# Modulation bias moved from accumulator seeding to a transposed column table, and a finer first split of the FFN1 stages

A Trainium2 kernel in Tile, reviewed for correctness before it was run.

## The reference

~~~python
import jax, jax.numpy as jnp
from jax import lax
import numpy as np
D_MODEL = 2048
BATCH = 1
SEQ = 256
DEPTH = 1
HEAD_DIM = 128
ATTN_WIDTH = D_MODEL // 2
ATTN_HEADS = ATTN_WIDTH // HEAD_DIM
CONV_WIDTH = D_MODEL - ATTN_WIDTH
CONV_GROUPS = CONV_WIDTH // HEAD_DIM
MIX_WIDTH = ATTN_WIDTH + CONV_WIDTH
IN_WIDTH = 3 * ATTN_WIDTH + 2 * CONV_WIDTH
DILATED_PATTERNS = ((128, 1), (512, 4), (2048, 16))
CONV_KERNEL = 31
D_FF = 5632
ROPE_THETA = 10000.0
NORM_EPS = 1e-6
N_MOD = 9
MASK_VALUE = -1e30
kernel_name = "hybrid_dilated_attn_conformer_conv_macaron"
def rms_norm(x, g):
    xf = x.astype(jnp.float32)
    y = xf * lax.rsqrt(jnp.mean(xf * xf, axis=-1, keepdims=True) + NORM_EPS)
    return (y * g.astype(jnp.float32)).astype(x.dtype)
def layer_norm(x, g, b):
    xf = x.astype(jnp.float32)
    mu = jnp.mean(xf, axis=-1, keepdims=True)
    xc = xf - mu
    y = xc * lax.rsqrt(jnp.mean(xc * xc, axis=-1, keepdims=True) + NORM_EPS)
    return (y * g.astype(jnp.float32) + b.astype(jnp.float32)).astype(x.dtype)
def modulate(h, shift, scale):
    return h * (1.0 + scale[:, None, :]) + shift[:, None, :]
def rope(t, pos):
    half = HEAD_DIM // 2
    inv_freq = ROPE_THETA ** (-jnp.arange(half, dtype=jnp.float32) / half)
    ang = pos.astype(jnp.float32)[:, None] * inv_freq[None, :]
    cos = jnp.cos(ang)[None, :, None, :]
    sin = jnp.sin(ang)[None, :, None, :]
    tf = t.astype(jnp.float32)
    t1, t2 = tf[..., :half], tf[..., half:]
    return jnp.concatenate([t1 * cos - t2 * sin, t2 * cos + t1 * sin], axis=-1).astype(t.dtype)
def dilated_window_attention(q, k, v, dilation, n_side):
    B, S, H, Dh = q.shape
    L = S // dilation
    blk = n_side
    nb = -(-L // blk)
    Lp = nb * blk
    def to_classes(t):
        return t.reshape(B, L, dilation, H, Dh).transpose(0, 2, 3, 1, 4)
    qc = jnp.pad(to_classes(q), ((0, 0), (0, 0), (0, 0), (0, Lp - L), (0, 0)))
    qb = qc.reshape(B, dilation, H, nb, blk, Dh)
    def key_blocks(t):
        tp = jnp.pad(to_classes(t), ((0, 0), (0, 0), (0, 0), (blk, Lp - L + blk), (0, 0)))
        tb = tp.reshape(B, dilation, H, nb + 2, blk, Dh)
        return jnp.concatenate([tb[:, :, :, :-2], tb[:, :, :, 1:-1], tb[:, :, :, 2:]], axis=4)
    kb = key_blocks(k)
    vb = key_blocks(v)
    m_q = jnp.arange(nb)[:, None] * blk + jnp.arange(blk)[None, :]
    m_k = jnp.arange(nb)[:, None] * blk - blk + jnp.arange(3 * blk)[None, :]
    rel = m_k[:, None, :] - m_q[:, :, None]
    valid = (jnp.abs(rel) <= n_side) & (m_k[:, None, :] >= 0) & (m_k[:, None, :] < L)
    s = jnp.einsum('bdhnqe,bdhnke->bdhnqk', qb, kb,
                   preferred_element_type=jnp.float32) * (Dh ** -0.5)
    s = jnp.where(valid, s, MASK_VALUE)
    lse = jax.nn.logsumexp(s, axis=-1)
    p = jnp.exp(s - lse[..., None])
    o = jnp.einsum('bdhnqk,bdhnke->bdhnqe', p, vb.astype(jnp.float32))
    o = o.reshape(B, dilation, H, Lp, Dh)[:, :, :, :L]
    o = o.transpose(0, 3, 1, 2, 4).reshape(B, S, H, Dh)
    lse = lse.reshape(B, dilation, H, Lp)[..., :L]
    lse = lse.transpose(0, 3, 1, 2).reshape(B, S, H)
    return o, lse
def swiglu(h, w_gate, w_up, w_down):
    return (jax.nn.silu(h @ w_gate) * (h @ w_up)) @ w_down
def setup_inputs(seed: int = 0) -> dict:
    key = jax.random.key(seed)
    ks = jax.random.split(key, 32)
    f32 = jnp.float32
    def nrm(k, shape, fan_in):
        return jax.random.normal(k, shape, f32) * (fan_in ** -0.5)
    def gain(k, n):
        return 1.0 + 0.01 * jax.random.normal(k, (DEPTH, n), f32)
    def small(k, n):
        return 0.01 * jax.random.normal(k, (DEPTH, n), f32)
    return {
        "x": jax.random.normal(ks[0], (BATCH, SEQ, D_MODEL), f32),
        "c": jax.random.normal(ks[1], (BATCH, D_MODEL), f32),
        "w_ada": nrm(ks[2], (DEPTH, D_MODEL, N_MOD * D_MODEL), D_MODEL),
        "b_ada": small(ks[3], N_MOD * D_MODEL),
        "ffn1_pre_g": gain(ks[4], D_MODEL),
        "ffn1_w_gate": nrm(ks[5], (DEPTH, D_MODEL, D_FF), D_MODEL),
        "ffn1_w_up": nrm(ks[6], (DEPTH, D_MODEL, D_FF), D_MODEL),
        "ffn1_w_down": nrm(ks[7], (DEPTH, D_FF, D_MODEL), D_FF),
        "ffn1_post_g": gain(ks[8], D_MODEL),
        "mix_pre_g": gain(ks[9], D_MODEL),
        "w_in": nrm(ks[10], (DEPTH, D_MODEL, IN_WIDTH), D_MODEL),
        "conv_w": nrm(ks[11], (DEPTH, CONV_KERNEL, CONV_WIDTH), CONV_KERNEL),
        "conv_b": small(ks[12], CONV_WIDTH),
        "conv_ln_g": gain(ks[13], CONV_WIDTH),
        "conv_ln_b": small(ks[14], CONV_WIDTH),
        "attn_out_g": gain(ks[15], ATTN_WIDTH),
        "conv_out_g": gain(ks[16], CONV_WIDTH),
        "w_out": nrm(ks[17], (DEPTH, MIX_WIDTH, D_MODEL), MIX_WIDTH),
        "mix_post_g": gain(ks[18], D_MODEL),
        "ffn2_pre_g": gain(ks[19], D_MODEL),
        "ffn2_w_gate": nrm(ks[20], (DEPTH, D_MODEL, D_FF), D_MODEL),
        "ffn2_w_up": nrm(ks[21], (DEPTH, D_MODEL, D_FF), D_MODEL),
        "ffn2_w_down": nrm(ks[22], (DEPTH, D_FF, D_MODEL), D_FF),
        "ffn2_post_g": gain(ks[23], D_MODEL),
    }
def reference(x, c, w_ada, b_ada, ffn1_pre_g, ffn1_w_gate, ffn1_w_up, ffn1_w_down,
              ffn1_post_g, mix_pre_g, w_in, conv_w, conv_b, conv_ln_g, conv_ln_b,
              attn_out_g, conv_out_g, w_out, mix_post_g, ffn2_pre_g, ffn2_w_gate,
              ffn2_w_up, ffn2_w_down, ffn2_post_g):
    B, S, D = x.shape
    pos = jnp.arange(S, dtype=jnp.int32)
    c_act = jax.nn.silu(c)
    for l in range(DEPTH):
        mod = c_act @ w_ada[l] + b_ada[l]
        (sh1, sc1, g1, sh2, sc2, g2, sh3, sc3, g3) = jnp.split(mod, N_MOD, axis=-1)
        h = modulate(rms_norm(x, ffn1_pre_g[l]), sh1, sc1)
        f = swiglu(h, ffn1_w_gate[l], ffn1_w_up[l], ffn1_w_down[l])
        x = x + 0.5 * g1[:, None, :] * rms_norm(f, ffn1_post_g[l])
        h = modulate(rms_norm(x, mix_pre_g[l]), sh2, sc2)
        proj = h @ w_in[l]
        q, k, v, c_val, c_gate = jnp.split(
            proj, [ATTN_WIDTH, 2 * ATTN_WIDTH, 3 * ATTN_WIDTH, 3 * ATTN_WIDTH + CONV_WIDTH],
            axis=-1)
        q = rope(q.reshape(B, S, ATTN_HEADS, HEAD_DIM), pos)
        k = rope(k.reshape(B, S, ATTN_HEADS, HEAD_DIM), pos)
        v = v.reshape(B, S, ATTN_HEADS, HEAD_DIM)
        outs, lses = [], []
        for window, dilation in DILATED_PATTERNS:
            o_i, lse_i = dilated_window_attention(q, k, v, dilation, window // (2 * dilation))
            outs.append(o_i)
            lses.append(lse_i)
        wts = jax.nn.softmax(jnp.stack(lses, axis=0), axis=0)
        attn = jnp.einsum('pbsh,pbshe->bshe', wts, jnp.stack(outs, axis=0))
        attn = attn.reshape(B, S, ATTN_WIDTH).astype(x.dtype)
        u = c_val * jax.nn.sigmoid(c_gate)
        u = lax.conv_general_dilated(
            u, conv_w[l][:, None, :].astype(u.dtype), window_strides=(1,),
            padding=[((CONV_KERNEL - 1) // 2, (CONV_KERNEL - 1) // 2)],
            dimension_numbers=('NWC', 'WIO', 'NWC'),
            feature_group_count=CONV_WIDTH) + conv_b[l]
        u = jax.nn.silu(layer_norm(u, conv_ln_g[l], conv_ln_b[l]))
        merged = jnp.concatenate([rms_norm(attn, attn_out_g[l]),
                                  rms_norm(u, conv_out_g[l])], axis=-1) @ w_out[l]
        x = x + g2[:, None, :] * rms_norm(merged, mix_post_g[l])
        h = modulate(rms_norm(x, ffn2_pre_g[l]), sh3, sc3)
        f = swiglu(h, ffn2_w_gate[l], ffn2_w_up[l], ffn2_w_down[l])
        x = x + 0.5 * g3[:, None, :] * rms_norm(f, ffn2_post_g[l])
    return x
_first_inputs = setup_inputs
def setup_inputs(seed=0):
    import zlib
    import numpy as np
    out = dict(_first_inputs(seed))
    spreads = {}
    factors = {'b_ada': 4.024,
     'ffn1_pre_g': 8.0,
     'ffn1_post_g': 8.0,
     'mix_pre_g': 8.0,
     'conv_b': 53.798,
     'conv_ln_g': 64.0,
     'conv_ln_b': 64.0,
     'attn_out_g': 64.0,
     'conv_out_g': 64.0,
     'mix_post_g': 47.539,
     'ffn2_pre_g': 64.0,
     'ffn2_post_g': 64.0}
    for name, (base, spread) in spreads.items():
        noise = np.random.default_rng([zlib.crc32(name.encode()), seed]).standard_normal(out[name].shape)
        drawn = base * np.exp(spread * noise) if base else spread * noise
        out[name] = __import__('jax').numpy.asarray(drawn.astype(out[name].dtype))
    for name, factor in factors.items():
        out[name] = (out[name] * factor).astype(out[name].dtype)
    return out
_narrow_inputs = setup_inputs
def setup_inputs(seed=0):
    out = dict(_narrow_inputs(seed))
    wider = {'conv_ln_g': 7.63,
     'conv_ln_b': 8.08,
     'attn_out_g': 7.93,
     'conv_out_g': 7.96,
     'mix_post_g': 5.54,
     'ffn2_pre_g': 7.74,
     'ffn2_post_g': 11.78}
    for name, times in wider.items():
        mean = out[name].mean()
        out[name] = (mean + times * (out[name] - mean)).astype(out[name].dtype)
    return out
_drawn_inputs = setup_inputs
def setup_inputs(seed=0):
    import zlib
    import numpy as np
    out = dict(_drawn_inputs(seed))
    spreads = {}
    factors = {}
    for name, (base, spread) in spreads.items():
        noise = np.random.default_rng([zlib.crc32(name.encode()), seed]).standard_normal(out[name].shape)
        drawn = base * np.exp(spread * noise) if base else spread * noise
        out[name] = __import__('jax').numpy.asarray(drawn.astype(out[name].dtype))
    for name, factor in factors.items():
        out[name] = (out[name] * factor).astype(out[name].dtype)
    return out
~~~

## The kernel before

This version passed the check below.

~~~python
from contextlib import ExitStack
import numpy as np
import concourse.bass as bass
import concourse.tile as tile
from concourse import mybir
from concourse._compat import with_exitstack
F32 = mybir.dt.float32
F32R = mybir.dt.float32r
AF = mybir.ActivationFunctionType
ALU = mybir.AluOpType
AX = mybir.AxisListType
PSUM = bass.MemoryType.PSUM
P = 128
D = 2048
S = 256
NT = S // P
F = 5632
NK = D // P
BLK = 512
HD = 128
HEADS = 8
HB = 4
AW = 1024
CW = 1024
NCT = CW // P
TAPS = 31
PAD = TAPS // 2
EPS = 1e-6
CH = 2
MW = 1024
HEAD = 4
TAIL = 4
JF = 4
CRATE = 1.8
LRATE = 0.72
MRATE = 0.8
RD = 2
AD = 2
UD = 1
RAW = 7
HILO = 4
SLOT = 4 * (S + 2 * PAD)
STAGES1 = ((0, 4), (4, 8), (8, 12), (12, 16))
STAGES2 = ((0, 4), (4, 10), (10, 16))
@with_exitstack
def encoder_layer(ctx, tc, a, consts, out):
    nc = tc.nc
    keep = ctx.enter_context(tc.tile_pool(name="keep", bufs=1))
    wpool = ctx.enter_context(tc.tile_pool(name="wpool", bufs=HILO))
    mpool = ctx.enter_context(tc.tile_pool(name="mpool", bufs=2))
    work = ctx.enter_context(tc.tile_pool(name="work", bufs=1))
    psum = ctx.enter_context(tc.tile_pool(name="psum", bufs=3 * NT, space=PSUM))
    tpsum = ctx.enter_context(tc.tile_pool(name="tpsum", bufs=2, space=PSUM))
    def f32(t):
        return t.bitcast(F32)
    def tr_ps(name):
        return tpsum.tile([P, 512], F32, tag="tr", name=name)
    def mm_ps(name):
        return [psum.tile([P, BLK], F32, tag="mm", name=f"{name}_t{t}") for t in range(NT)]
    def small(name, n, dt=F32):
        return work.tile([P, n], dt, tag="small", bufs=12, name=name)
    def junk(name):
        return work.tile([P, BLK], F32, tag="junk", name=name)
    lanes = []
    def lane(gen, rate):
        entry = [gen, rate, 0.0]
        lanes.append(entry)
        return entry
    def step(entry):
        try:
            next(entry[0])
        except StopIteration:
            lanes.remove(entry)
    later = []
    def defer(chunks, fn):
        later.append([chunks, fn])
    def tick():
        for entry in list(later):
            entry[0] -= 1
            if entry[0] <= 0:
                later.remove(entry)
                entry[1]()
        for entry in list(lanes):
            entry[2] += entry[1]
            while entry[2] >= 1.0 and entry in lanes:
                entry[2] -= 1.0
                step(entry)
    def drain(entry):
        while entry in lanes:
            step(entry)
    def drain_all():
        for entry in list(lanes):
            drain(entry)
    ident = keep.tile([P, P], F32, name="ident")
    crow = work.tile([NK, P], F32, tag="rows", name="crow")
    nc.scalar.dma_start(crow, a["c"].rearrange("o (j p) -> (o j) p", p=P))
    nc.scalar.dma_start(ident, consts["ident"])
    ones = keep.tile([P, P], F32, name="ones")
    nc.vector.memset(ones, 1.0)
    mhalf = keep.tile([P, 1], F32, name="mhalf")
    nc.vector.memset(mhalf, -0.5)
    cact = keep.tile([P, NK], F32, name="cact")
    ps = tr_ps("ps_c")
    nc.tensor.transpose(ps[:, :NK], crow, ident[:NK, :NK])
    nc.scalar.activation(cact, ps[:, :NK], AF.Silu)
    pcols = {}
    def load_cols(names, i):
        rows = work.tile([P, P], F32, tag="rows", name=f"rows{i}")
        at = 0
        for name in names:
            n = a[name].shape[1] // P
            nc.gpsimd.dma_start(rows[at:at + n, :], a[name].rearrange("o (j p) -> (o j) p", p=P))
            pcols[name] = (at, n, i)
            at += n
        prm = keep.tile([P, sum(a[n].shape[1] for n in names) // P], F32, name=f"prm{i}")
        ps = tr_ps(f"ps_prm{i}")
        nc.tensor.transpose(ps[:, :at], rows[:at, :], ident[:at, :at])
        nc.scalar.copy(prm[:, :at], ps[:, :at])
        pcols[i] = prm
    def pcol(name, j=None):
        o, n, i = pcols[name]
        prm = pcols[i]
        return prm[:, o:o + n] if j is None else prm[:, o + j:o + j + 1]
    x = keep.tile([P, NT, D], F32, name="x")
    w_ada = a["w_ada"]
    b_ada = a["b_ada"]
    def mod_sum(vs, c0, n):
        both = mpool.tile([P, MW], F32, tag="acc", name=f"acc{vs[0]}_{c0}")
        nc.gpsimd.memset(both, 0.0)
        accs = []
        for m, v in enumerate(vs):
            n0 = v * D + c0
            acc = both[:, m * n:(m + 1) * n]
            nc.gpsimd.dma_start(acc[0:1, :], b_ada[0:1, n0:n0 + n])
            accs.append(acc)
        kt = CH * BLK // n
        for j0 in range(0, NK, kt):
            ws = []
            for v in vs:
                n0 = v * D + c0
                raw = wpool.tile([P, CH, BLK], F32, tag="raw", bufs=RAW, name=f"ada{v}_{c0}_{j0}")
                w = raw.rearrange("p a b -> p (a b)").rearrange("p (j n) -> p j n", n=n)
                nc.sync.dma_start(w, w_ada[j0 * P:(j0 + kt) * P, n0:n0 + n].rearrange(
                    "(j p) n -> p j n", p=P))
                ws.append(w)
            for j in range(kt):
                for w, acc in zip(ws, accs):
                    nc.vector.scalar_tensor_tensor(acc, w[:, j, :], cact[:, j0 + j:j0 + j + 1], acc,
                                                   op0=ALU.mult, op1=ALU.add)
            for v in vs:
                yield
        return accs
    def mod_cols(vs, dsts, c0, n):
        accs = yield from mod_sum(vs, c0, n)
        for v, dst, acc in zip(vs, dsts, accs):
            for m in range(0, n, BLK):
                nj = min(BLK, n - m) // P
                ps = tr_ps(f"psc{v}_{c0 + m}")
                for j in range(nj):
                    nc.tensor.transpose(ps[:, j * P:(j + 1) * P], acc[:, m + j * P:m + (j + 1) * P],
                                        ident)
                jk = junk(f"jc{v}_{c0 + m}")
                for j in range(nj):
                    d = (c0 + m) // P + j
                    nc.scalar.activation(jk[:, :P], ps[:, j * P:(j + 1) * P], AF.Copy,
                                         accum_out=dst[:, d:d + 1])
    def affine_tiles(i):
        return (keep.tile([P, NK], F32, name=f"A{i}"), keep.tile([P, NK], F32, name=f"B{i}"))
    def mod_affine(vsh, vsc, gname, A, B, c0, n):
        if 2 * n <= MW:
            yield from mod_cols((vsc, vsh), (A, B), c0, n)
        else:
            yield from mod_cols((vsc,), (A,), c0, n)
            yield from mod_cols((vsh,), (B,), c0, n)
        j0, j1 = c0 // P, (c0 + n) // P
        nc.vector.scalar_tensor_tensor(A[:, j0:j1], A[:, j0:j1], 1.0, pcol(gname)[:, j0:j1],
                                       op0=ALU.add, op1=ALU.mult)
    def mod_gate(v, gname, factor, gc):
        for c0 in range(0, D, MW):
            yield from mod_cols((v,), (gc,), c0, MW)
        nc.vector.scalar_tensor_tensor(gc, gc, factor, pcol(gname), op0=ALU.mult, op1=ALU.mult)
    def gate_tile(gc, i):
        G = [slot(f"a{p}4", [P, NT, BLK], f"G{i}{p}") for p in "hl"]
        for n in range(0, D, BLK):
            ps = tr_ps(f"psg{i}_{n}")
            for j in range(BLK // P):
                g = gc[:, n // P + j:n // P + j + 1]
                nc.tensor.matmul(ps[:, j * P:(j + 1) * P], g.to_broadcast([P, P]), ident,
                                 start=True, stop=True)
            nc.scalar.copy(G[n // MW][:, n % MW // BLK, :], ps)
        return G
    def slot(tag, shape, name, dt=F32):
        n = int(np.prod(shape[1:]))
        t = work.tile([P, SLOT if tag in ("ah5", "al5") else 4 * S], dt, tag=tag, name=name)[:, :n]
        if len(shape) == 3:
            t = t.rearrange("p (a b) -> p a b", b=shape[2])
        elif len(shape) == 4:
            t = t.rearrange("p (a b c) -> p a b c", b=shape[2], c=shape[3])
        return t
    class Parts:
        def __init__(self, base, tag, slots):
            self.base, self.tag, self.hi, self.lo = base, tag, [], []
            for i in slots:
                self.add(i)
        def add(self, i):
            self.put(len(self.hi), f"{self.tag}h{i}", f"{self.tag}l{i}")
        def put(self, n, hi, lo):
            for parts, tag, p in ((self.hi, hi, "h"), (self.lo, lo, "l")):
                parts.extend([None] * (n + 1 - len(parts)))
                parts[n] = slot(tag, [P, 4, S], f"{self.base}{p}{n}", F32R)
        def h(self, k, n=1):
            return self.hi[k // 4][:, k % 4:k % 4 + n, :]
        def l(self, k, n=1):
            return self.lo[k // 4][:, k % 4:k % 4 + n, :]
    def wchunk(w, r0, kt, cols, name):
        raw = wpool.tile([P, CH, BLK], F32, tag="raw", bufs=RAW, name=f"raw_{name}")
        hi = wpool.tile([P, CH, BLK], F32R, tag="hi", name=f"hi_{name}")
        lo = wpool.tile([P, CH, BLK], F32R, tag="lo", name=f"lo_{name}")
        r, h, l = raw[:, :kt, :], hi[:, :kt, :], lo[:, :kt, :]
        n = BLK // len(cols)
        for m, n0 in enumerate(cols):
            nc.sync.dma_start(r[:, :, m * n:(m + 1) * n],
                              w[r0:r0 + kt * P, n0:n0 + n].rearrange("(j p) n -> p j n", p=P))
        nc.scalar.copy(h, r)
        nc.vector.tensor_tensor(l, r, f32(h), op=ALU.subtract)
        return h, l
    class Group:
        def __init__(self, ps, xT, w, k0, nk, n0, name, first=True, last=True, kx=0):
            self.ps, self.xT, self.w, self.k0, self.nk, self.name = ps, xT, w, k0, nk, name
            self.cols = n0 if isinstance(n0, tuple) else (n0,)
            self.first, self.last, self.kx = first, last, kx
            self.chunks = -(-nk // CH)
        def load(self, c):
            kt = min(CH, self.nk - c * CH)
            return wchunk(self.w, (self.k0 + c * CH) * P, kt, self.cols, f"{self.name}_{c}")
        def products(self, c, t, hl):
            ts = slice(t * P, (t + 1) * P)
            o = self.ps[t]
            for j in range(min(CH, self.nk - c * CH)):
                k = c * CH + j
                xh = self.xT.h(self.kx + k)[:, 0, ts]
                xl = self.xT.l(self.kx + k)[:, 0, ts]
                h, l = hl[0][:, j, :], hl[1][:, j, :]
                nc.tensor.matmul(o, xh, h, start=self.first and k == 0, stop=False)
                nc.tensor.matmul(o, xh, l, start=False, stop=False)
                nc.tensor.matmul(o, xl, h, start=False, stop=self.last and k == self.nk - 1)
    def in_step(work):
        hls = [g.load(c) for g, c in work]
        for t in range(NT):
            for (g, c), hl in zip(work, hls):
                g.products(c, t, hl)
        for _ in work:
            tick()
    def group(*args, head=0, tail=0, **kw):
        g = Group(*args, **kw)
        head = min(head, g.chunks - tail)
        mid = range(head, g.chunks - tail)
        for cs in (range(head), *([c] for c in mid), range(g.chunks - tail, g.chunks)):
            in_step([(g, c) for c in cs])
    def square_sum(src, dst, name):
        nc.scalar.activation(junk(name)[:, :src.shape[-1]], src, AF.Square, accum_out=dst)
    def rstd_parts(ssp, n, name, act=False):
        k = ssp.shape[-1]
        ms, r = small(f"s_{name}", 1), small(name, 1)
        if act:
            nc.scalar.activation(junk(f"j_{name}")[:, :k], ssp, AF.Copy, scale=1.0 / n, bias=EPS / k,
                                 accum_out=ms)
        else:
            nc.vector.tensor_reduce(ms, ssp, axis=AX.X, op=ALU.add)
            nc.vector.tensor_scalar(ms, ms, 1.0 / n, EPS, op0=ALU.mult, op1=ALU.add)
        nc.gpsimd.tensor_tensor(r, ms, mhalf, op=ALU.pow)
        return r
    def diag_of(r, name, act=False):
        d = work.tile([P, P], F32, tag="diag", bufs=2, name=name)
        if act:
            nc.scalar.activation(d, ident, AF.Copy, scale=r)
        else:
            nc.vector.tensor_scalar(d, ident, r, None, op0=ALU.mult)
        return d
    def split_to(dst, k, n, src, ts=slice(0, S)):
        hi, lo = dst.h(k, n)[:, :, ts], dst.l(k, n)[:, :, ts]
        nc.scalar.copy(hi, src)
        nc.vector.tensor_tensor(lo, src, f32(hi), op=ALU.subtract)
    def pre_norm(hT, dg, A, B, j0, j1, i, t0=0, t1=NT):
        n = (t1 - t0) * P
        for j in range(j0, j1, 2):
            ps = tr_ps(f"pst{i}_{j}_{t0}")
            hf = work.tile([P, 2, S], F32, tag="hf", bufs=2, name=f"hf{i}_{j}_{t0}")
            h = hf[:, :, :n]
            for jj in range(2):
                o = ps[:, jj * S:jj * S + n]
                for t in range(t0, t1):
                    nc.tensor.matmul(o[:, (t - t0) * P:(t - t0 + 1) * P],
                                     x[:, t, (j + jj) * P:(j + jj + 1) * P], dg[t],
                                     start=True, stop=True)
                nc.scalar.activation(h[:, jj, :], o, AF.Identity,
                                     bias=B[:, j + jj:j + jj + 1], scale=A[:, j + jj:j + jj + 1])
            split_to(hT, j, 2, h, slice(t0 * P, t1 * P))
    def transposed(src, ps, n=2):
        for jj in range(n):
            for t in range(NT):
                nc.tensor.transpose(ps[:, jj * S + t * P:jj * S + (t + 1) * P],
                                    src[:, t, jj * P:(jj + 1) * P], ident)
        return ps.rearrange("p (j s) -> p j s", s=S)
    def post_block(f, ssp, G, t, db):
        square_sum(f[db][:, t, :], ssp[:, t * 4 + db:t * 4 + db + 1], "jp")
        nc.vector.tensor_tensor(f[db][:, t, :], f[db][:, t, :], G[db // 2][:, db % 2, :],
                                op=ALU.mult)
    def f_tiles(i, tags=("fs0", "fs1", "fs2", "fs3")):
        return [slot(tag, [P, NT, BLK], f"f{i}_{db}") for db, tag in enumerate(tags)]
    def post_rstd(ssp, i, t):
        return rstd_parts(ssp[:, t * 4:(t + 1) * 4], D, f"pr{i}_{t}")
    def post_add(f, r, i, t):
        sx = small(f"sx{i}_{t}", 4)
        for db in range(4):
            xs = x[:, t, db * BLK:(db + 1) * BLK]
            nc.vector.scalar_tensor_tensor(xs, f[db][:, t, :], r, xs, op0=ALU.mult, op1=ALU.add)
            square_sum(xs, sx[:, db:db + 1], "jx")
        return diag_of(rstd_parts(sx, D, f"r{i}_{t}"), f"dg{i}_{t}")
    def next_norm(f, ssp, A, B, j1, i):
        hT = Parts(f"h{i}", "h", range(4))
        jh = min(HEAD * CH, j1)
        dg = [post_add(f, post_rstd(ssp, i, 0), i, 0)]
        pre_norm(hT, dg, A, B, 0, JF, i, 0, 1)
        dg.append(post_add(f, post_rstd(ssp, i, 1), i, 1))
        pre_norm(hT, dg, A, B, JF, jh, i, 0, 1)
        pre_norm(hT, dg, A, B, 0, jh, i, 1, 2)
        pre_norm(hT, dg, A, B, jh, j1, i)
        return hT, dg
    def act_out(aT, i, gs, pu, name):
        k0 = 4 * len(aT.hi)
        ac = work.tile([P, NT, BLK], F32, tag="ac", name=f"ac{name}")
        for t in range(NT):
            nc.vector.tensor_tensor(ac[:, t, :], pu[t], gs[:, t, :], op=ALU.mult)
        def turn(q):
            src = transposed(ac[:, :, q * 256:(q + 1) * 256], tr_ps(f"pa{name}_{q}"))
            split_to(aT, k0 + 2 * q, 2, src)
        aT.add(i)
        defer(AD, lambda: turn(0))
        defer(AD + 1, lambda: turn(1))
    def gs_tile(name):
        return work.tile([P, NT, BLK], F32, tag="gs", name=f"gs{name}")
    def ffn_up(aT, slot_i, hT, wg, wu, b, i):
        pg = mm_ps(f"pg{i}_{b}")
        group(pg, hT, wg, 0, NK, b * BLK, f"g{i}_{b}")
        gs = gs_tile(f"{i}_{b}")
        for t in range(NT):
            nc.scalar.activation(gs[:, t, :], pg[t], AF.Silu)
        pu = mm_ps(f"pu{i}_{b}")
        group(pu, hT, wu, 0, NK, b * BLK, f"u{i}_{b}")
        act_out(aT, slot_i, gs, pu, f"{i}_{b}")
    def ffn_down(f, aT, wd, ba, bb, th, G, ssp, i):
        for db in range(4):
            pd = mm_ps(f"pd{i}_{th}_{db}")
            group(pd, aT, wd, ba * 4, (bb - ba) * 4, db * BLK, f"d{i}_{th}_{db}",
                  tail=TAIL if th == 1 and db == 3 else 0)
            for t in range(NT):
                if th == 0:
                    nc.scalar.copy(f[db][:, t, :], pd[t])
                else:
                    nc.vector.tensor_tensor(f[db][:, t, :], pd[t], f[db][:, t, :], op=ALU.add)
                if th == 1:
                    post_block(f, ssp, G, t, db)
    ROUNDS = ((0, 6, (0, 1, 2, 3, 4, 5)), (6, 11, (0, 1, 2, 3, 5)))
    def ffn_start(hT, wg, wu, i, stages, mods_of, norm_of, last_lane, begin=None):
        nb = ROUNDS[0][1]
        aT = Parts(f"a{i}_0", "a", ())
        sums = {}
        for b in range(nb):
            for n, w in enumerate("gu"):
                sums[w, b] = slot(f"a{'hl'[n]}{b}" if b < 4 else f"fs{2 * (b - 4) + n}",
                                  [P, NT, BLK], f"sum{w}{i}_{b}")
        def open_group(w, b, s, ka, kb, ps, first=True, last=True):
            wt = wg if w == "g" else wu
            return Group(ps, hT, wt, ka, kb - ka, b * BLK, f"{w}{i}_{b}_{s}_{ka}", kx=ka,
                         first=first, last=last)
        def run(g):
            for c in range(g.chunks):
                in_step([(g, c)])
        order = [(w, b) for b in range(nb) for w in "gu"]
        for s, (k0, k1) in enumerate(stages):
            begun, ahead = {}, 0
            if s == 0 and begin:
                begun, ahead = begin(open_group, run, order)
            nxt = None
            if s + 1 < len(stages):
                nxt = lane(mods_of(s + 1), 4 * (stages[s + 1][1] - k1) / (nb * (k1 - k0) - 2 - ahead))
            else:
                lane(*last_lane)
            for w, b in order:
                if nxt is not None and (w, b) == order[-1]:
                    drain(nxt)
                    norm_of(s + 1)
                ps, ka = begun.get((w, b), (None, k0))
                if ps is None:
                    ps = mm_ps(f"p{w}{i}_{b}_{s}")
                if ka < k1:
                    run(open_group(w, b, s, ka, k1, ps, first=ka == k0))
                dst = sums[w, b]
                for t in range(NT):
                    if s == 0:
                        nc.scalar.copy(dst[:, t, :], ps[t])
                    else:
                        nc.vector.tensor_tensor(dst[:, t, :], ps[t], dst[:, t, :], op=ALU.add)
                if s + 1 == len(stages):
                    if w == "g":
                        gs = gs_tile(f"{i}_{b}")
                        for t in range(NT):
                            nc.scalar.activation(gs[:, t, :], dst[:, t, :], AF.Silu)
                    else:
                        act_out(aT, ROUNDS[0][2][b], gs, [dst[:, t, :] for t in range(NT)], f"{i}_{b}")
        return aT
    def ffn_rest(hT, aT, wg, wu, wd, gate, i):
        for th, (ba, bb, slots) in enumerate(ROUNDS):
            if th > 0:
                aT = Parts(f"a{i}_{th}", "a", ())
                for b in range(ba, bb):
                    ffn_up(aT, slots[b - ba], hT, wg, wu, b, i)
            else:
                f = f_tiles(i)
                ssp = small(f"ssp{i}", 8)
            G = gate() if th == 1 else None
            ffn_down(f, aT, wd, ba, bb, th, G, ssp, i)
        return f, ssp
    A1, B1 = affine_tiles(1)
    A2, B2 = affine_tiles(2)
    A3, B3 = affine_tiles(3)
    def stage_mods(vsh, vsc, gname, A, B, k0, k1):
        while k0 < k1:
            n = min(BLK // P, k1 - k0)
            yield from mod_affine(vsh, vsc, gname, A, B, k0 * P, n * P)
            k0 += n
    def ffn1_mods(s):
        return stage_mods(0, 1, "ffn1_pre_g", A1, B1, *STAGES1[s])
    def ffn2_mods(s):
        return stage_mods(6, 7, "ffn2_pre_g", A3, B3, *STAGES2[s])
    sx = [small(f"sx0_{t}", 4) for t in range(NT)]
    first = ffn1_mods(0)
    for n in range(4 * STAGES1[0][1]):
        next(first)
        if n % 2 == 1 and n < 8:
            db = n // 2
            for t in range(NT):
                xs = x[:, t, db * BLK:(db + 1) * BLK]
                nc.sync.dma_start(xs, a["x"][t * P:(t + 1) * P, db * BLK:(db + 1) * BLK])
                square_sum(xs, sx[t][:, db:db + 1], "jx")
        if n == 0:
            load_cols(("ffn1_pre_g", "mix_pre_g", "ffn2_pre_g", "ffn1_post_g", "mix_post_g",
                       "ffn2_post_g"), 0)
    dg = [diag_of(rstd_parts(sx[t], D, f"r0_{t}", act=True), f"dg0_{t}", act=True) for t in range(NT)]
    for _ in first:
        pass
    hT = Parts("h1", "h", range(4))
    pre_norm(hT, dg, A1, B1, *STAGES1[0], "1_0")
    def begin2(open_group, run, order):
        gs, k1 = {}, STAGES2[0][1]
        for w, b in order[:2]:
            ps = mm_ps(f"p{w}2_{b}_0")
            gs[w, b] = open_group(w, b, 0, 0, k1, ps)
        in_step([(g, c) for g in gs.values() for c in range(g.chunks)])
        return {k: (g.ps, k1) for k, g in gs.items()}, k1
    load_cols(("conv_b", "conv_ln_g", "conv_ln_b", "attn_out_g", "conv_out_g"), 1)
    g1, g2, g3 = [keep.tile([P, NK], F32, name=f"gc{i}") for i in (1, 2, 3)]
    def later_mods():
        yield from mod_gate(2, "ffn1_post_g", 0.5, g1)
        for c0 in range(0, D, MW):
            yield from mod_affine(3, 4, "mix_pre_g", A2, B2, c0, MW)
        yield from mod_gate(5, "mix_post_g", 1.0, g2)
    aT = ffn_start(hT, a["ffn1_w_gate"], a["ffn1_w_up"], 1, STAGES1, ffn1_mods,
                   lambda s: pre_norm(hT, dg, A1, B1, *STAGES1[s], f"1_{s}"),
                   (later_mods(), LRATE))
    f, ssp = ffn_rest(hT, aT, a["ffn1_w_gate"], a["ffn1_w_up"], a["ffn1_w_down"],
                      lambda: gate_tile(g1, 1), 1)
    drain_all()
    hT, dg = next_norm(f, ssp, A2, B2, NK, 2)
    w_in = a["w_in"]
    cos = work.tile([P, NT, HD // 2], F32, name="cos")
    sin = work.tile([P, NT, 2, HD // 2], F32, name="sin")
    lnc = work.tile([P, NT, S], F32, name="lnc")
    nc.sync.dma_start(cos, consts["cos"].rearrange("(t p) h -> p t h", p=P))
    nc.sync.dma_start(sin, consts["sin"].rearrange("(t p) (r h) -> p t r h", p=P, r=2))
    nc.sync.dma_start(lnc, consts["lnc"].rearrange("(t p) k -> p t k", p=P))
    cw = work.tile([P, NCT, TAPS], F32, name="cw")
    cwr = work.tile([TAPS, CW], F32, tag="gs", name="cwr")
    nc.sync.dma_start(cwr, a["conv_w"])
    for ct in range(NCT):
        ps = tr_ps(f"pcw{ct}")
        nc.tensor.transpose(ps[:, :TAPS], cwr[:, ct * P:(ct + 1) * P], ident[:TAPS, :TAPS])
        nc.scalar.copy(cw[:, ct, :], ps[:, :TAPS])
    UW = S + 2 * PAD
    uT = [slot(f"a{p}5", [P, 4, UW], f"uT{p}") for p in "hl"]
    co = [slot(f"ah{i}", [P, 4, S], f"co{i}") for i in range(2)]
    attn = [slot(f"ah{2 + i}", [P, NT, BLK], f"attn{i}") for i in range(2)]
    for u in uT:
        nc.gpsimd.memset(u[:, :, :PAD], 0.0)
        nc.gpsimd.memset(u[:, :, PAD + S:], 0.0)
    def in_group(o, name, head=0):
        ps = mm_ps(f"p{name}")
        group(ps, hT, w_in, 0, NK, o, name, head=head)
        return ps
    def conv():
        for ct in range(0, NCT, 2):
            for k in range(TAPS):
                for c in (ct, ct + 1):
                    d = co[c // 4][:, c % 4, :]
                    src = uT[c // 4][:, c % 4, k:k + S]
                    w = cw[:, c, k:k + 1]
                    if k == 0:
                        nc.vector.tensor_scalar(d, src, w, pcol("conv_b", c), op0=ALU.mult,
                                                op1=ALU.add)
                    else:
                        nc.vector.scalar_tensor_tensor(d, src, w, d, op0=ALU.mult, op1=ALU.add)
                yield
    def rope_T(pt, name, tag):
        src = [p.rearrange("p (h r e) -> p h r e", h=HB, r=2) for p in pt]
        ra = gs_tile(f"ra_{name}")
        rb = work.tile([P, NT, BLK], F32, tag="ac", name=f"rb_{name}")
        rav = ra.rearrange("p t (h r e) -> p t h r e", h=HB, r=2)
        rbv = rb.rearrange("p t (h r e) -> p t h r e", h=HB, r=2)
        c = [cos[:, t, None, None, :].to_broadcast([P, HB, 2, HD // 2]) for t in range(NT)]
        for t in range(NT):
            nc.vector.tensor_tensor(rav[:, t], src[t], c[t], op=ALU.mult)
            for r in range(2):
                sg = sin[:, t, r, None, :].to_broadcast([P, HB, HD // 2])
                nc.vector.tensor_tensor(rbv[:, t, :, r, :], src[t][:, :, 1 - r, :], sg, op=ALU.mult)
            nc.gpsimd.tensor_tensor(ra[:, t, :], ra[:, t, :], rb[:, t, :], op=ALU.add)
        T = slot(tag, [P, HB, S], f"T{name}")
        def turn(q):
            pst = transposed(ra[:, :, q * 256:(q + 1) * 256], tr_ps(f"prt_{name}_{q}"))
            nc.scalar.copy(T[:, 2 * q:2 * q + 2, :], pst)
        defer(RD, lambda: turn(0))
        defer(RD + 1, lambda: turn(1))
        return T
    scale = HD ** -0.5
    v_of = {}
    sa = small("sa", 4)
    def attention(hb, qT, kT):
        eTs = [slot(f"al{2 + i}", [P, 2, NT, S], f"eT{hb}_{i}") for i in range(2)]
        sms, zs = {}, {}
        def scores(h):
            pss = tr_ps(f"pss{hb}_{h}")
            for t in range(NT):
                nc.tensor.matmul(pss[:, t * S:(t + 1) * S], qT[:, h, t * P:(t + 1) * P], kT[:, h, :],
                                 start=True, stop=True)
            sm = work.tile([P, NT, S], F32, tag="hf", bufs=2, name=f"sm{hb}_{h}")
            nc.vector.scalar_tensor_tensor(sm, pss.rearrange("p (t k) -> p t k", k=S), scale, lnc,
                                           op0=ALU.mult, op1=ALU.add)
            nmx = small(f"nmx{hb}_{h}", NT)
            nc.vector.tensor_reduce(nmx, sm, axis=AX.X, op=ALU.max, negate=True)
            z = work.tile([P, NT], F32, tag="z", bufs=5, name=f"z{hb}_{h}")
            for t in range(NT):
                nc.scalar.activation(sm[:, t, :], sm[:, t, :], AF.Exp, bias=nmx[:, t:t + 1], scale=1.0,
                                     accum_out=z[:, t:t + 1])
            nc.vector.reciprocal(z, z)
            sms[h], zs[h] = sm, z
        def turn(h):
            pse = tr_ps(f"pse{hb}_{h}")
            for kt in range(NT):
                for t in range(NT):
                    nc.tensor.transpose(pse[:, kt * S + t * P:kt * S + (t + 1) * P],
                                        sms[h][:, t, kt * P:(kt + 1) * P], ident)
            nc.scalar.copy(eTs[h // 2][:, h % 2], pse.rearrange("p (k s) -> p k s", s=S))
        def output(h):
            eT, v = eTs[h // 2][:, h % 2], v_of[hb]
            pso = tr_ps(f"pso{hb}_{h}")
            for t in range(NT):
                for kt in range(NT):
                    nc.tensor.matmul(pso[:, t * HD:(t + 1) * HD], eT[:, kt, t * P:(t + 1) * P],
                                     v[:, kt, h * HD:(h + 1) * HD], start=(kt == 0), stop=(kt == NT - 1))
            for t in range(NT):
                nc.scalar.activation(attn[hb][:, t, h * HD:(h + 1) * HD], pso[:, t * HD:(t + 1) * HD],
                                     AF.Copy, scale=zs[h][:, t:t + 1])
        for _ in range(RD + 1):
            yield
        for n in range(HB + 1):
            if n < HB:
                scores(n)
                yield
            if n > 0:
                turn(n - 1)
                yield
        while hb not in v_of:
            yield
        for h in range(HB):
            output(h)
            yield
        for t in range(NT):
            square_sum(attn[hb][:, t, :], sa[:, t * 2 + hb:t * 2 + hb + 1], "ja")
    mT = Parts("m", "h", ())
    def attn_parts(hb, hi, lo):
        mT.put(hb, hi, lo)
        for q in range(2):
            k = hb * 4 + 2 * q
            src = transposed(attn[hb][:, :, q * 256:(q + 1) * 256], tr_ps(f"pma{k}"))
            h = work.tile([P, 2, S], F32, tag="hf", bufs=2, name=f"hfm_{k}")
            for jj in range(2):
                nc.scalar.activation(h[:, jj, :], src[:, jj, :], AF.Copy,
                                     scale=pcol("attn_out_g", k + jj))
            split_to(mT, k, 2, h)
            yield
    def heads(hb):
        qT = rope_T(in_group(hb * BLK, f"q{hb}"), f"q{hb}", f"fs{2 * hb}")
        kT = rope_T(in_group(AW + hb * BLK, f"k{hb}"), f"k{hb}", f"fs{2 * hb + 1}")
        def chain():
            yield from attention(hb, qT, kT)
            yield
            yield from attn_parts(hb, *(("fs0", "fs1") if hb == 0 else ("hh1", "hl1")))
        att = chain()
        if hb == 1:
            att = lane(att, 1.0)
        pv = in_group(2 * AW + hb * BLK, f"v{hb}")
        v = slot(f"al{hb}", [P, NT, BLK], f"v{hb}")
        for t in range(NT):
            nc.scalar.copy(v[:, t, :], pv[t])
        v_of[hb] = v
        return att
    def chan_sum(src, name):
        ps = tr_ps(name)
        for ct in range(NCT):
            nc.tensor.matmul(ps[:, :S], ones, src(ct), start=(ct == 0), stop=(ct == NCT - 1))
        return ps[:, :S]
    def co_at(ct):
        return co[ct // 4][:, ct % 4, :]
    def rstd_cols(ps, n, name):
        rep = work.tile([P, S], F32, tag="ln", name=f"rep{name}")
        nc.scalar.activation(rep, ps, AF.Copy, scale=1.0 / n, bias=EPS)
        yield
        pt = tr_ps(f"pt{name}")
        for t in range(NT):
            nc.tensor.transpose(pt[:, t * P:(t + 1) * P], rep[:, t * P:(t + 1) * P], ident)
        r = small(f"rc{name}", NT)
        nc.vector.tensor_copy(r, pt.rearrange("p (t s) -> p t s", s=P)[:, :NT, 0])
        nc.gpsimd.tensor_tensor(r, r, mhalf.to_broadcast([P, NT]), op=ALU.pow)
        return r
    def layer_norm():
        sqt = [slot(f"a{p}5", [P, 4, S], f"sq{p}") for p in "hl"]
        def sq(ct):
            return sqt[ct // 4][:, ct % 4, :]
        mu = work.tile([P, S], F32, tag="ln", name="mu")
        nc.scalar.activation(mu, chan_sum(co_at, "psmu"), AF.Copy, scale=1.0 / CW)
        yield
        for ct in range(NCT):
            nc.vector.tensor_tensor(co_at(ct), co_at(ct), mu, op=ALU.subtract)
            nc.scalar.activation(sq(ct), co_at(ct), AF.Square)
            if ct % 4 == 3:
                yield
        yield
        rl = yield from rstd_cols(chan_sum(sq, "psvar"), CW, "l")
        yield
        ps = tr_ps("psrl")
        for t in range(NT):
            nc.tensor.matmul(ps[:, t * P:(t + 1) * P], rl[:, t:t + 1].to_broadcast([P, P]), ident,
                             start=True, stop=True)
        rlr = work.tile([P, S], F32, tag="ln", name="rlr")
        nc.scalar.copy(rlr, ps[:, :S])
        yield
        for ct in range(NCT):
            c = co_at(ct)
            nc.vector.tensor_tensor(c, c, rlr, op=ALU.mult)
            nc.scalar.activation(c, c, AF.Silu, bias=pcol("conv_ln_b", ct),
                                 scale=pcol("conv_ln_g", ct))
            if ct % 2 == 1:
                yield
        for ct in range(0, NCT, 2):
            if ct % 4 == 0:
                mT.put(2 + ct // 4, f"hh{2 + ct // 4}", f"hl{2 + ct // 4}")
            h = work.tile([P, 2, S], F32, tag="hf", bufs=2, name=f"hfc_{ct}")
            for jj in range(2):
                nc.scalar.activation(sq(ct + jj), co_at(ct + jj), AF.Square)
                nc.vector.tensor_scalar(h[:, jj, :], co_at(ct + jj), pcol("conv_out_g", ct + jj), None,
                                        op0=ALU.mult)
            split_to(mT, 8 + ct, 2, h)
            yield
        rc["conv"] = yield from rstd_cols(chan_sum(sq, "pscr"), CW, "c")
    def conv_chain():
        yield from conv()
        conv_entry[1] = 1.0
        while 1 not in v_of:
            yield
        yield from layer_norm()
    rc = {}
    QC = BLK // 2
    conv_entry = None
    for g in range(CW // QC):
        ps = in_group((3 * AW + g * QC, 3 * AW + CW + g * QC), f"c{g}", head=HEAD if g == 0 else 0)
        gs = gs_tile(f"c{g}")
        ac = work.tile([P, NT, BLK], F32, tag="ac", name=f"cac{g}")
        for t in range(NT):
            nc.scalar.activation(gs[:, t, :QC], ps[t][:, QC:], AF.Sigmoid)
            nc.vector.tensor_tensor(ac[:, t, :QC], ps[t][:, :QC], gs[:, t, :QC], op=ALU.mult)
        def turn(g=g, ac=ac):
            nonlocal conv_entry
            src = transposed(ac[:, :, :QC], tr_ps(f"pcu{g}"))
            c = 2 * (g % 2)
            nc.scalar.copy(uT[g // 2][:, c:c + 2, PAD:PAD + S], src)
            if g == 0:
                conv_entry = lane(conv_chain(), CRATE)
        defer(UD, turn)
    G2 = gate_tile(g2, 2)
    att0 = lane(heads(0), 1.0)
    att1 = heads(1)
    drain(att0)
    att1[1] = 1.4
    mods = lane(ffn2_mods(0), MRATE)
    f = f_tiles("m", ("fs2", "fs3", "al0", "al1"))
    ssp = small("sspm", 8)
    w_out = a["w_out"]
    pos = [mm_ps(f"po{db}") for db in range(3)]
    for db in range(3):
        group(pos[db], mT, w_out, 0, 4, db * BLK, f"oa{db}", last=False)
    drain(att1)
    ra = [rstd_parts(sa[:, t * 2:t * 2 + 2], AW, f"ra{t}") for t in range(NT)]
    for db in range(4):
        if db < 3:
            po = pos[db]
            group(po, mT, w_out, 4, 4, db * BLK, f"ob{db}", first=False, kx=4)
        else:
            po = mm_ps("po3")
            group(po, mT, w_out, 0, 8, db * BLK, "oa3")
        for t in range(NT):
            nc.scalar.activation(f[db][:, t, :], po[t], AF.Copy, scale=ra[t])
    drain(conv_entry)
    drain(mods)
    r2 = rc["conv"]
    for db in range(4):
        po = mm_ps(f"pc{db}")
        group(po, mT, w_out, 8, 8, db * BLK, f"oc{db}", kx=8, tail=TAIL if db == 3 else 0)
        for t in range(NT):
            nc.vector.scalar_tensor_tensor(f[db][:, t, :], po[t], r2[:, t:t + 1],
                                           f[db][:, t, :], op0=ALU.mult, op1=ALU.add)
            post_block(f, ssp, G2, t, db)
    hT, dg = next_norm(f, ssp, A3, B3, STAGES2[0][1], 3)
    aT = ffn_start(hT, a["ffn2_w_gate"], a["ffn2_w_up"], 2, STAGES2, ffn2_mods,
                   lambda s: pre_norm(hT, dg, A3, B3, *STAGES2[s], f"3_{s}"),
                   (mod_gate(8, "ffn2_post_g", 0.5, g3), 0.3), begin2)
    f, ssp = ffn_rest(hT, aT, a["ffn2_w_gate"], a["ffn2_w_up"], a["ffn2_w_down"],
                      lambda: gate_tile(g3, 3), 2)
    for t in range(NT):
        r = post_rstd(ssp, 4, t)
        for db in range(4):
            s = slice(db * BLK, (db + 1) * BLK)
            o = f[db][:, t, :]
            nc.vector.scalar_tensor_tensor(o, o, r, x[:, t, s], op0=ALU.mult, op1=ALU.add)
            nc.sync.dma_start(out[t * P:(t + 1) * P, s], o)
def _constants():
    half = HD // 2
    inv = np.float32(10000.0) ** (-np.arange(half, dtype=np.float32) / np.float32(half))
    ang = np.arange(S, dtype=np.float32)[:, None] * inv.astype(np.float32)[None, :]
    ang = ang.astype(np.float64)
    i = np.arange(S)[:, None]
    j = np.arange(S)[None, :]
    count = np.zeros((S, S), np.int64)
    for window, dilation in ((128, 1), (512, 4), (2048, 16)):
        n = window // (2 * dilation)
        count += ((i - j) % dilation == 0) & (np.abs(i - j) // dilation <= n)
    lnc = np.where(count > 0, np.log(np.maximum(count, 1)), -1e30)
    return {
        "ident": np.eye(P, dtype=np.float32),
        "cos": np.cos(ang).astype(np.float32),
        "sin": np.concatenate([-np.sin(ang), np.sin(ang)], axis=1).astype(np.float32),
        "lnc": lnc.astype(np.float32),
    }
_LAYERED = ("w_ada", "ffn1_w_gate", "ffn1_w_up", "ffn1_w_down", "w_in", "conv_w", "w_out",
            "ffn2_w_gate", "ffn2_w_up", "ffn2_w_down", "x")
_INS = ("x", "c", "w_ada", "b_ada", "ffn1_pre_g", "ffn1_w_gate", "ffn1_w_up", "ffn1_w_down",
        "ffn1_post_g", "mix_pre_g", "w_in", "conv_w", "conv_b", "conv_ln_g", "conv_ln_b",
        "attn_out_g", "conv_out_g", "w_out", "mix_post_g", "ffn2_pre_g", "ffn2_w_gate",
        "ffn2_w_up", "ffn2_w_down", "ffn2_post_g")
def kernel(**inputs):
    import concourse.bacc as _bacc
    from concourse.bass_utils import run_bass_kernel_spmd as _run
    nc = _bacc.Bacc("TRN2", target_bir_lowering=False, num_devices=1)
    arrays, a, consts = {}, {}, {}
    for name in _INS:
        v = np.ascontiguousarray(inputs[name])
        if name in _LAYERED:
            v = v.reshape(v.shape[1:])
        arrays[f"in_{name}"] = v
        a[name] = nc.dram_tensor(f"in_{name}", v.shape, mybir.dt.from_np(v.dtype),
                                 kind="ExternalInput").ap()
    for name, v in _constants().items():
        arrays[f"const_{name}"] = v
        consts[name] = nc.dram_tensor(f"const_{name}", v.shape, mybir.dt.from_np(v.dtype),
                                      kind="ExternalInput").ap()
    out = nc.dram_tensor("out", (S, D), F32, kind="ExternalOutput").ap()
    with tile.TileContext(nc) as tc:
        encoder_layer(tc, a, consts, out)
    r = _run(nc, [arrays], core_ids=[0])
    return r.results[0]["out"].reshape(1, S, D)
~~~

## The change

The change shortens the start of the kernel. FFN1's first contraction stage is cut from four k-blocks to two, so its matmuls can begin after half as much of `w_ada` has been streamed. The modulation accumulators are no longer zeroed and seeded with `b_ada` by small GpSimd DMAs. The first k-block writes each accumulator with a plain multiply, and the bias is added afterwards from `bcol`, a table built by two contiguous loads and two transposes.

~~~diff
--- before.py
+++ after.py
@@ -39,9 +39,9 @@
 UD = 1
 RAW = 7
 HILO = 4
 SLOT = 4 * (S + 2 * PAD)
-STAGES1 = ((0, 4), (4, 8), (8, 12), (12, 16))
+STAGES1 = ((0, 2), (2, 4), (4, 8), (8, 12), (12, 16))
 STAGES2 = ((0, 4), (4, 10), (10, 16))
 @with_exitstack
 def encoder_layer(ctx, tc, a, consts, out):
     nc = tc.nc
@@ -91,9 +91,9 @@
     def drain_all():
         for entry in list(lanes):
             drain(entry)
     ident = keep.tile([P, P], F32, name="ident")
-    crow = work.tile([NK, P], F32, tag="rows", name="crow")
+    crow = work.tile([NK, P], F32, tag="rows", bufs=3, name="crow")
     nc.scalar.dma_start(crow, a["c"].rearrange("o (j p) -> (o j) p", p=P))
     nc.scalar.dma_start(ident, consts["ident"])
     ones = keep.tile([P, P], F32, name="ones")
     nc.vector.memset(ones, 1.0)
@@ -104,9 +104,9 @@
     nc.tensor.transpose(ps[:, :NK], crow, ident[:NK, :NK])
     nc.scalar.activation(cact, ps[:, :NK], AF.Silu)
     pcols = {}
     def load_cols(names, i):
-        rows = work.tile([P, P], F32, tag="rows", name=f"rows{i}")
+        rows = work.tile([P, P], F32, tag="rows", bufs=3, name=f"rows{i}")
         at = 0
         for name in names:
             n = a[name].shape[1] // P
             nc.gpsimd.dma_start(rows[at:at + n, :], a[name].rearrange("o (j p) -> (o j) p", p=P))
@@ -122,18 +122,19 @@
         prm = pcols[i]
         return prm[:, o:o + n] if j is None else prm[:, o + j:o + j + 1]
     x = keep.tile([P, NT, D], F32, name="x")
     w_ada = a["w_ada"]
-    b_ada = a["b_ada"]
+    nb = a["b_ada"].shape[1] // P
+    bcol = keep.tile([P, nb], F32, name="bcol")
+    def load_bias(j0, j1):
+        rows = work.tile([P, P], F32, tag="rows", bufs=3, name=f"brows{j0}")
+        nc.scalar.dma_start(rows[:j1 - j0, :], a["b_ada"].rearrange("o (j p) -> (o j) p", p=P)[j0:j1, :])
+        ps = tr_ps(f"ps_b{j0}")
+        nc.tensor.transpose(ps[:, :j1 - j0], rows[:j1 - j0, :], ident[:j1 - j0, :j1 - j0])
+        nc.scalar.copy(bcol[:, j0:j1], ps[:, :j1 - j0])
     def mod_sum(vs, c0, n):
         both = mpool.tile([P, MW], F32, tag="acc", name=f"acc{vs[0]}_{c0}")
-        nc.gpsimd.memset(both, 0.0)
-        accs = []
-        for m, v in enumerate(vs):
-            n0 = v * D + c0
-            acc = both[:, m * n:(m + 1) * n]
-            nc.gpsimd.dma_start(acc[0:1, :], b_ada[0:1, n0:n0 + n])
-            accs.append(acc)
+        accs = [both[:, m * n:(m + 1) * n] for m in range(len(vs))]
         kt = CH * BLK // n
         for j0 in range(0, NK, kt):
             ws = []
             for v in vs:
@@ -143,11 +144,15 @@
                 nc.sync.dma_start(w, w_ada[j0 * P:(j0 + kt) * P, n0:n0 + n].rearrange(
                     "(j p) n -> p j n", p=P))
                 ws.append(w)
             for j in range(kt):
+                ck = cact[:, j0 + j:j0 + j + 1]
                 for w, acc in zip(ws, accs):
-                    nc.vector.scalar_tensor_tensor(acc, w[:, j, :], cact[:, j0 + j:j0 + j + 1], acc,
-                                                   op0=ALU.mult, op1=ALU.add)
+                    if j0 + j == 0:
+                        nc.vector.tensor_scalar(acc, w[:, j, :], ck, None, op0=ALU.mult)
+                    else:
+                        nc.vector.scalar_tensor_tensor(acc, w[:, j, :], ck, acc, op0=ALU.mult,
+                                                       op1=ALU.add)
             for v in vs:
                 yield
         return accs
     def mod_cols(vs, dsts, c0, n):
@@ -163,8 +168,11 @@
                 for j in range(nj):
                     d = (c0 + m) // P + j
                     nc.scalar.activation(jk[:, :P], ps[:, j * P:(j + 1) * P], AF.Copy,
                                          accum_out=dst[:, d:d + 1])
+            d0, d1 = c0 // P, (c0 + n) // P
+            nc.vector.tensor_tensor(dst[:, d0:d1], dst[:, d0:d1],
+                                    bcol[:, v * NK + d0:v * NK + d1], op=ALU.add)
     def affine_tiles(i):
         return (keep.tile([P, NK], F32, name=f"A{i}"), keep.tile([P, NK], F32, name=f"B{i}"))
     def mod_affine(vsh, vsc, gname, A, B, c0, n):
         if 2 * n <= MW:
@@ -444,8 +452,9 @@
                 xs = x[:, t, db * BLK:(db + 1) * BLK]
                 nc.sync.dma_start(xs, a["x"][t * P:(t + 1) * P, db * BLK:(db + 1) * BLK])
                 square_sum(xs, sx[t][:, db:db + 1], "jx")
         if n == 0:
+            load_bias(0, P)
             load_cols(("ffn1_pre_g", "mix_pre_g", "ffn2_pre_g", "ffn1_post_g", "mix_post_g",
                        "ffn2_post_g"), 0)
     dg = [diag_of(rstd_parts(sx[t], D, f"r0_{t}", act=True), f"dg0_{t}", act=True) for t in range(NT)]
     for _ in first:
@@ -459,8 +468,9 @@
             gs[w, b] = open_group(w, b, 0, 0, k1, ps)
         in_step([(g, c) for g in gs.values() for c in range(g.chunks)])
         return {k: (g.ps, k1) for k, g in gs.items()}, k1
     load_cols(("conv_b", "conv_ln_g", "conv_ln_b", "attn_out_g", "conv_out_g"), 1)
+    load_bias(P, nb)
     g1, g2, g3 = [keep.tile([P, NK], F32, name=f"gc{i}") for i in (1, 2, 3)]
     def later_mods():
         yield from mod_gate(2, "ffn1_post_g", 0.5, g1)
         for c0 in range(0, D, MW):
~~~

## The check

The check is the build for the chip, then a run in the instruction-level simulator with its race detector on. The run must end, and the outputs must be finite and agree with the reference within bounds. The ways it can end:

A. it passes
B. a data race: two accesses to the same memory (SBUF, PSUM or DRAM) that nothing orders, a PSUM bank conflict among them
C. a semaphore race: a wait that different increments can meet, or an increment or clear that is not ordered with a wait and can change what the wait sees
D. deadlock or hang: instructions wait on each other for ever, whether the build finds the cycle, the simulator stops, or the run times out
E. NaN or inf turns up in an output or on the way
F. wrong values: finite, but they differ from the reference by more than the check allows
G. a read of memory that was never written or still holds another tile's data, or an access out of bounds
H. the build refuses the kernel: no space, an operand or instruction that the hardware rules do not allow, or a check of the builder such as low-precision accumulation
I. the chip stops the program with an error

## The review, before the run

**SBUF space** (least trusted). Per-partition bytes, assuming each tile is padded to 32 B:
- `keep`: about 19,200, of which `bcol` is 144·4 = 576.
- `wpool`: (7+4+4)·4096 = 61,440.
- `mpool`: 8,192.
- `work`: about 122,300. This covers ten 4 KiB `a` slots, two of 4,576 B, eight `h` slots, four `fs` slots, `ac`, `gs`, `hf`, the constants, and `rows` at 3·512.

The total is about 211,100, against about 208 KiB. The change adds 1,600 B and leaves about 1.7 KB. A coarser 128 B padding would push it over, so this is the main build risk. All three `rows` calls agree on `bufs=3`.

**Accumulator initialisation.** With the memset gone, `both` starts unwritten. At `j0 + j == 0` the loop over `zip(ws, accs)` writes every half with `tensor_scalar(acc, w[:, j, :], ck, None, op0=ALU.mult)`. Later trips accumulate. `mod_cols` transposes only columns inside `n`, so for n=256 with two vectors the unwritten columns 512–1023 are never read. Safe.

**Accumulator slots.** The first write moves from GpSimd to DVE, with `acc` still at two buffers. Only one modulation lane is live at a time: `drain(nxt)` ends each stage lane opened in `ffn_start`, `later_mods` starts in the last stage, and `drain_all()` closes it. Earlier accumulators' transposes therefore precede the new first write in code. No slot cycle.

**Bias layout.** `load_bias` puts `b_ada[j*128+p]` at `rows[j-j0, p]`, and the transpose gives `bcol[p, j]`. Element d·128+p of vector v is column v·16+d, which is `bcol[:, v * NK + d0:v * NK + d1]`. `dst[p, d]` is the sum over partitions of accumulator column d·128+p, so the layouts match. The bias is added once, before `A` is combined as (1+scale)·gain and before the gate's factor.

**Bias availability.** `load_bias(0, P)` is traced at n==0, before the tail of `mod_cols` reads columns 0–1 and 16–17. Vectors 0–7 end at column 127. Vector 8 needs 128–143, which `load_bias(P, nb)` loads before `ffn_start`. The 16-row load is transposed with `rows[:16]` and `ident[:16, :16]`, so nothing unwritten is read. The outer `nb` (144) is not disturbed by the local `nb` in `ffn_start`.

**Ordering on A and B.** ACT writes the columns through `accum_out`, DVE adds in place, and ACT reads them as scale and bias in `pre_norm`. These are plain tile accesses. `A` already took this ACT-to-DVE path.

**First loop.** `range(4 * STAGES1[0][1])` is now 8. `mod_sum` with n=256 has kt=4, so 4 trips × 2 yields = 8. The x loads fire at n=1, 3, 5, 7, so all four blocks and all `sx` columns are written. `for _ in first` then runs the tail.

**Stage arithmetic.** The stage 0 rate is 4·2/(12−2) = 0.8 over 11 ticks, and stage 1 is 4·4/10 = 1.6. Any remainder is drained before `norm_of`. Each two-block group is one chunk, with `start` on k==0 and `stop` on the last k. Its PSUM result is copied at s==0 and added afterwards. The last stage is unchanged, so the timing of `g1` relative to `gate_tile` holds.

**Shared hT tile.** Stages 0 and 1 now share `hi[0]`/`lo[0]`. `pre_norm` writes blocks 2:4 while matmuls may still read 0:2. The bytes are disjoint, and `STAGES2` already splits blocks 8–11 at 10 in the same way.

**PSUM.** Six `mm` banks plus two `tr` banks still make eight. The two extra transposes use the existing `tr` rotation, and ACT evacuates each.

**Numerics.** The modulation path is fp32 throughout. In that path only the order of the bias addition changes.

Chances: A 0.88, B 0.01, C 0.005, D 0.03, E 0.005, F 0.02, G 0.01, H 0.035, I 0.005.
Forecast: A.

## The result

The version passed the check. It also gave the right result on a Trainium2 chip.

## Which parts matter

Each of these was run through the same check:

- the change without its part at lines 43 to 43 (from `STAGES1 = ((0, 4), (4, 8), (8, 12), (12, 16))`) of the kernel before: passed the check
- the change without its part at lines 95 to 95 (from `crow = work.tile([NK, P], F32, tag="rows", name="crow")`) of the kernel before: was refused by the build ("AssertionError: In a pool, same tags must have the same bufs, align_bytes and offset, but bufs 3 != 1 or align_bytes 32 != 32 or offset None != None for rows /   line 797, in kernel: encoder_layer(tc, a, consts, out) /   line 456, in encoder_layer: load_bias(0, P)")

## Why

Two parts of the change were put back, one at a time. With `STAGES1` put back to four stages, the kernel still passed, so the bias table does not depend on the finer split. With only the `crow` line put back, the build refused the kernel: "In a pool, same tags must have the same bufs". That run shows the three `rows` calls must agree. It does not show that three slots are needed. All three at one slot, the old bias path with the new stages, and each slip named below were not run.

**First write of each accumulator.** The memset is gone, so the tile starts unwritten. At `j0 + j == 0` the loop over `zip(ws, accs)` runs `nc.vector.tensor_scalar(acc, w[:, j, :], ck, None, op0=ALU.mult)` for every vector. All later k-blocks take the accumulating branch. For n=256 and two vectors, columns 512–1023 are never written, but the transposes read only columns inside each `acc`, so nothing reads them. Testing `j == 0` would restart the sum at every `j0` and give wrong values. Seeding one vector only would read unwritten bytes.

**Layout of the bias.** `load_bias` puts `b_ada[j*128+p]` on row j − j0 and transposes it to `bcol[p, j]`. Vector v, block d, lies in column v·16+d, which is `bcol[:, v * NK + d0:v * NK + d1]`. `accum_out` leaves the same element in `dst[p, d]`. The old code put the bias in partition 0 only, so the column sum counted it once; the new add also counts it once. It stands before the (A+1)·gain step and before the gate's factor. After either, the values would be wrong.

**When the table is ready.** `load_bias(0, P)` is traced at n == 0, and the first reader is the tail of `first`. Vectors 0–7 end at column 127. Vector 8 needs columns 128–143, which `load_bias(P, nb)` writes before `ffn_start` is called. Tile orders these plain accesses by dependency. A reader traced before its writer would have read unwritten columns.

**Start-up loop.** `range(4 * STAGES1[0][1])` is now 8. With n=256, `kt` is 4, so there are 4 trips of 2 yields, also 8. The four column blocks of `x` are loaded at n = 1, 3, 5 and 7, so 8 steps are just enough. A first stage of one block would give 4 steps and load only two of the four column blocks.

**Stage lanes.** In stage 0 the lane advances 0.8 per tick over 11 ticks, 8.8 in all, so the generator's tail may be left over. `drain(nxt)` completes it before `norm_of(s + 1)`, so a stage lane's bias add precedes its use in `pre_norm`; the stages without such a lane are closed by `for _ in first`, `drain_all()` and `drain(mods)`. In FFN1, `gate_tile(g1, 1)` is called before `drain_all()`: `mod_gate(2, ...)` needs 33 steps, and 24 + 48 + 80 = 152 ticks at 0.72 give about 109. In FFN2 no drain follows `mod_gate(8, ...)`; counting closes it. It needs 33 steps. Before `gate_tile(g3, 3)` there are 36 + 48 + 80 = 164 ticks at 0.3, about 49 steps.

**Shared tile.** Stages 0 and 1 share `hi[0]` and `lo[0]`. Blocks 2:4 are written while blocks 0:2 may still be read, and the bytes are disjoint. `STAGES2` already splits a four-block tile at 10.

**Space.** The code gives 19,200 + 61,440 + 8,192 + 122,304 = 211,136 B per partition with 32 B padding. The Trainium skill's SBUF page puts the usable space near 208 KiB, 212,992 B. The change adds 576 B for `bcol` and 1,024 B for `rows`. The tool message prints `align_bytes 32`, which supports the padding used.

The evidence does not settle whether the change is faster, nor how much space the build counted as free.

## On a chip

A simulator pass alone leaves open the timing on a chip, and what stale memory would do where the simulator fills NaN; by the code, the unwritten accumulator columns are never read. Here the result states that a Trainium2 chip also gave the right values. Speed was not measured in anything shown.

## The review in hindsight

The forecast was right. Two steps decided it. One was following both accumulators through the `j0 + j == 0` branch and noting that the unwritten columns are never read. The other was matching `dst[p, d]` to column v·16+d of `bcol`.

The place it trusted least, SBUF space, was worked out with numbers. Its assumed 32 B padding is the figure the later tool message prints. Its line that all three `rows` calls "agree on `bufs=3`" names the condition whose breach the build refused when one call was put back.

Two cases were left out. "Only one modulation lane is live at a time" holds, but its reasons name `drain(nxt)` and `drain_all()`, while FFN2's stage 0 lane is closed by `drain(mods)`, and no drain follows FFN2's `mod_gate(8, ...)` lane. The new bias add sits in the tail of each `mod_cols` call, after its last yield, so the `mod_gate(8, ...)` lane's completion before `gate_tile(g3, 3)` rests on the tick count. The count has room, 49 steps against 33, so the conclusion stands.

## What to carry to other kernels

When a memset or seed is replaced by a writing first trip, check that the first-trip test covers all loop indices, that every operand in the loop gets it, and that no reader touches columns left unwritten. When work moves to the tail of a generator, find the drain or count the steps that complete it before its reader. When a tag's buffer count changes, change every call with that tag: one left at the default was refused by the build here.
